# Two-layer conditioned backbone with gated feed-forwards, a convolution and an attention block

A Trainium2 kernel in Tile, and a series of changes to it. Each change is traced through the code, then its result is given.

The kernel keeps the activations feature-major in SBUF and runs feed-forward, gated convolution, feed-forward, then feed-forward, grouped-query attention and feed-forward, with a modulated norm before each block. Weights arrive by DMA as a fixed stream: `w_prep` loads an item into a "raw" slot, ScalarE and VectorE split it into high and low tiles ("wh", "wl", six slots each), and `mm3` adds three matmuls per product in PSUM. Each block works on two column groups; the norm of the second group is parked in `pending` and issued by `settle` inside the next block's first projections or, after the last block, at the end. TensorE and the SP queue keep program order through `ORDERED`, while ready work on the other engines may be reordered. Tile derives the semaphores from who reads and writes each tile, and a tile takes its slot at its first write.

## The inputs

The reference program's inputs, by name, type and shape:

~~~text
x: float32 [1, 512, 1024]
c: float32 [1, 1024]
ctx: float32 [1, 256, 1024]
c_ctx: float32 [1024]
ada_w: float32 [2, 1024, 9216]
ada_b: float32 [2, 9216]
norm_g: float32 [2, 3, 1024]
final_g: float32 [1024]
ffn_w_in: float32 [2, 2, 1024, 5632]
ffn_w_out: float32 [2, 2, 2816, 1024]
conv_w_in: float32 [1, 1024, 3072]
conv_w: float32 [1, 3, 1024]
conv_w_out: float32 [1, 1024, 1024]
attn_w_qkv: float32 [1, 1024, 1536]
attn_q_g: float32 [1, 128]
attn_k_g: float32 [1, 128]
attn_w_o: float32 [1, 1024, 1024]
~~~

## The kernel

This version passes the check below.

~~~python
import numpy as np
from contextlib import ExitStack, contextmanager
import concourse.bass as bass
import concourse.tile as tile
from concourse import mybir
from concourse._compat import with_exitstack
from concourse.masks import make_identity
F32 = mybir.dt.float32
F32R = mybir.dt.float32r
BF16 = mybir.dt.bfloat16
AF = mybir.ActivationFunctionType
ALU = mybir.AluOpType
AX = mybir.AxisListType
PSUM = bass.MemoryType.PSUM
P = 128
D = 1024
KC = D // P
F = 2816
FC = F // P
NL = 512
NX = 256
NT = NL + NX
HEADS = 8
KVH = 2
HD = 128
EPS = 1e-6
GRID_W = 64
ROPE_THETA = 10000.0
NF = HD // 4
FFN_PARTS = (5, 5, 4, 4, 4)
CONV_PARTS = (4, 4)
ATTN_PARTS = (4, 4)
LAT, CTX = 0, 1
BOTH = ((LAT, 0, NL), (CTX, NL, NX))
HALVES = ((LAT, 0, NL // 2), (LAT, NL // 2, NL // 2))
ORDERED = {mybir.EngineType.PE, mybir.EngineType.SP}
BOOT_ORDERED = {mybir.EngineType.DVE, mybir.EngineType.Activation}
EARLY = ((0, 4), (0, 5))
VECTORS = (("cvec", 2 * KC), ("ada_b", 18 * KC), ("norm_g", 6 * KC), ("final_g", KC), ("conv_w", 3 * KC), ("attn_q_g", 2), ("attn_k_g", 2))
LN_EXP = "natural_log_exp_and_others"
@with_exitstack
def backbone(ctx: ExitStack, tc: tile.TileContext, a: dict, out: bass.AP):
    nc = tc.nc
    act, dve, pe = nc.scalar, nc.vector, nc.tensor
    const = ctx.enter_context(tc.tile_pool(name="const", bufs=1))
    xp = ctx.enter_context(tc.tile_pool(name="xp", bufs=1))
    tmp = ctx.enter_context(tc.tile_pool(name="tmp", bufs=4))
    wp = ctx.enter_context(tc.tile_pool(name="wp", bufs=3))
    def ctile(name, shape, dt=F32):
        return const.tile(shape, dt, name=name, tag=name)
    bank = {}
    @contextmanager
    def psum(**tags):
        with ExitStack() as st:
            for tag, n in tags.items():
                pool = st.enter_context(tc.tile_pool(name=f"ps{tag}", bufs=n, space=PSUM))
                for t in tag:
                    bank[t] = pool, tag
            yield
    def ptile(name, shape=(P, 512)):
        pool, tag = bank[name]
        return pool.tile(list(shape), F32, name=f"ps_{name}", tag=tag)
    packed = ctile("packed", [P, sum(n for _, n in VECTORS)])
    nc.sync.dma_start(packed, a["vectors"])
    vec, at = {}, 0
    for name, n in VECTORS:
        vec[name] = packed[:, at : at + n]
        at += n
    cvec = vec["cvec"].rearrange("p (k v) -> p k v", v=2)
    ada_b = vec["ada_b"].rearrange("p (i m k) -> p i m k", i=2, k=KC)
    norm_g = vec["norm_g"].rearrange("p (i s k) -> p i s k", i=2, k=KC)
    fin_g = vec["final_g"]
    conv_k = vec["conv_w"].rearrange("p (w k) -> p w k", k=KC)
    q_g, k_g = vec["attn_q_g"], vec["attn_k_g"]
    ones_r = ctile("ones_r", [P, P], F32R)
    dve.memset(ones_r.bitcast(F32), 1.0)
    pick = ctile("pick", [P, 2 * HEADS], F32R)
    dve.memset(pick.bitcast(F32), 0.0)
    dve.memset(pick[:, HEADS : HEADS + 1].bitcast(F32), 1.0)
    ones_f = ctile("ones_f", [P, 1])
    dve.memset(ones_f, 1.0)
    ones_b = ctile("ones_b", [P, 1], BF16)
    dve.memset(ones_b, 1.0)
    eps_t = {}
    for dim in (D, HD):
        eps_t[dim] = ctile(f"eps{dim}", [P, 1])
        dve.memset(eps_t[dim], EPS * dim / P)
    ident = ctile("ident", [P, P])
    make_identity(nc, ident)
    mods = [ctile(f"mods{i}", [P, 9, KC, 2]) for i in range(2)]
    scl = ctile("scl", [P, KC, 2])
    gat = ctile("gat", [P, KC, 2])
    stream = []
    def out_items(w, k0, npart):
        per = 4 if 4 * npart <= 2 * KC else 2
        for m0 in range(0, KC, per):
            stream.append((w[:, m0 : m0 + per, k0 : k0 + npart, :], per, npart))
    def w_list():
        for i in range(2):
            for s in range(3):
                if s == 1 and i == 0:
                    j0 = 0
                    for npart in CONV_PARTS:
                        for j in range(j0, j0 + npart):
                            stream.append((a["conv_w_in"][j][:, 0:2], 2, KC))
                            stream.append((a["conv_w_in"][j][:, 2:3], 1, KC))
                        out_items(a["conv_w_out"], j0, npart)
                        j0 += npart
                elif s == 1:
                    for t in range(6):
                        stream.append((a["attn_w_qkv"][t], 2, KC))
                    for h0 in (0, 4):
                        out_items(a["attn_w_o"], h0, 4)
                else:
                    b = 2 * i + (s // 2)
                    f0 = 0
                    for npart in FFN_PARTS:
                        for f in range(f0, f0 + npart):
                            stream.append((a["ffn_w_in"][b, f], 2, KC))
                        out_items(a["ffn_w_out"][b], f0, npart)
                        f0 += npart
    w_list()
    prepped = []
    def w_prep(n):
        src, nu, kc = stream[n]
        raw = wp.tile([P, 2 * D], F32, name=f"raw{n}", tag="raw", bufs=2)
        raw = raw[:, : nu * kc * P].rearrange("p (u k c) -> p u k c", u=nu, c=P)
        nc.sync.dma_start(raw, src)
        units, todo = [], []
        cuts = [slice(0, 4), slice(4, 8)] if n == 0 else [slice(0, kc)]
        per = KC // kc
        for u0 in range(0, nu, per):
            w = min(per, nu - u0)
            th, tl = (wp.tile([P, D], F32R, name=f"w{z}{n}_{u0}", tag="w" + z, bufs=6) for z in "hl")
            th, tl = (t[:, : w * kc * P].rearrange("p (u k c) -> p u k c", u=w, c=P) for t in (th, tl))
            units += [(th[:, u], tl[:, u]) for u in range(w)]
            todo += [(th[:, :, ks], tl[:, :, ks], raw[:, u0 : u0 + w, ks]) for ks in cuts]
        prepped.append(units)
        for t in todo[:: len(cuts)]:
            split(*t)
        return [t for n, t in enumerate(todo) if n % len(cuts)]
    nused = [0]
    def w_ahead(k):
        while len(prepped) < min(nused[0] + k, len(stream)):
            w_prep(len(prepped))
    def w_get(ahead=2):
        w_ahead(ahead)
        units = prepped[nused[0]]
        prepped[nused[0]] = None
        nused[0] += 1
        return units
    def split(dsth, dstl, src):
        act.activation(dsth, src, AF.Copy)
        dve.tensor_tensor(out=dstl, in0=src, in1=dsth.bitcast(F32), op=ALU.subtract)
    silu_c = ctile("silu_c", [P, KC, 2])
    ada_tasks = []
    ada_done = set()
    def ada_setup():
        act.activation(silu_c, cvec, AF.Sigmoid)
        dve.tensor_mul(silu_c, silu_c, cvec)
    def ada_put(i, hm, src_ps, vs):
        ks = slice(4 * (hm % 2), 4 * (hm % 2) + 4)
        for v in vs:
            dve.tensor_tensor(out=mods[i][:, hm // 2, ks, v], in0=src_ps[:, :, v], in1=ada_b[:, i, hm // 2, ks], op=ALU.add)
        ada_done.add((i, hm))
    boot_slots = [0]
    def ada_load(gp, i, hm):
        loaded = []
        for k in range(KC):
            n = boot_slots[0] % 10
            boot_slots[0] += 1
            w = gp.tile([P, 512], F32, name=f"adw{hm}_{k}", tag=f"g{'hl'[n % 2]}{n // 2}")
            nc.sync.dma_start(w, a["ada_w"][i, hm, :, k, :])
            loaded.append(w)
        return loaded
    def ada_direct(i, hm, loaded):
        ps = ptile("B")
        for k, w in enumerate(loaded):
            pe.matmul(ps[:2, :], silu_c[:, k, :], w, start=(k == 0), stop=(k == KC - 1))
            yield
        row = tmp.tile([P, NL], F32, name=f"adr{hm}", tag="t")
        act.activation(row[:2, :512], ps[:2, :], AF.Copy)
        pt = ptile("S", (P, 4, 2))
        for j in range(4):
            pe.transpose(pt[:, j, :], row[:2, j * P : (j + 1) * P], ident[:2, :2])
        ada_put(i, hm, pt, range(2))
    def ada_add(acc, w, k, v, first):
        if first:
            dve.tensor_scalar_mul(acc, w, silu_c[:, k, v : v + 1])
        else:
            dve.scalar_tensor_tensor(out=acc, in0=w, scalar=silu_c[:, k, v : v + 1], in1=acc, op0=ALU.mult, op1=ALU.add)
    def ada_split(i, hm, loaded):
        acc = apool.tile([P, 2, 512], F32, name=f"acc{i}_{hm}", tag="acc")
        for v in range(2):
            for k, w in enumerate(loaded):
                ada_add(acc[:, v, :], w, k, v, k == 0)
                yield
            pt = ptile("S", (P, 4, 2))
            for j in range(4):
                pe.matmul(pt[:, j, v : v + 1], acc[:, v, j * P : (j + 1) * P], ones_f, start=True, stop=True)
            ada_put(i, hm, pt, [v])
            yield
    def ada_task(i, hm, nv):
        st = {}
        def step(q):
            def run():
                if q == 0:
                    st["acc"] = apool.tile([P, 2, 512], F32, name=f"acc{i}_{hm}", tag="acc")
                acc = st["acc"]
                w = apool.tile([P, 2, 512], F32, name=f"aw{i}_{hm}_{q}", tag="aw", bufs=2)
                (nc.sync if (i, hm) in EARLY else nc.scalar).dma_start(w, a["ada_w"][i, hm, :, 2 * q : 2 * q + 2, :])
                for k in range(2):
                    for v in range(nv):
                        ada_add(acc[:, v, :], w[:, k, :], 2 * q + k, v, q == 0 and k == 0)
            return run
        def cut(v):
            acc = st["acc"][:, v, :]
            st["pieces"] = []
            for n in range(3):
                pc = apool.tile([P, 512], BF16, name=f"pc{i}_{hm}_{v}_{n}", tag=f"pc{n}")
                st["pieces"].append(pc)
                act.activation(pc, acc, AF.Copy)
                if n < 2:
                    dve.tensor_tensor(out=acc, in0=acc, in1=pc, op=ALU.subtract)
        def fin(v):
            if v == 0:
                st["pt"] = ptile("S", (P, 4, 2))
            for j in range(4):
                for n, pc in enumerate(st["pieces"]):
                    pe.matmul(st["pt"][:, j, v : v + 1], pc[:, j * P : (j + 1) * P], ones_b, start=(n == 0), stop=(n == 2))
        steps = [(False, step(q)) for q in range(3)]
        steps.append((False, lambda: (step(3)(), cut(0))))
        if nv == 1:
            steps.append((True, lambda: (fin(0), ada_put(i, hm, st["pt"], range(1)))))
        else:
            steps.append((True, lambda: (fin(0), cut(1))))
            steps.append((True, lambda: (fin(1), ada_put(i, hm, st["pt"], range(2)))))
        return steps
    def bg(n=1):
        for q in range(n):
            if ada_tasks and not (q and ada_tasks[0][0]):
                ada_tasks.pop(0)[1]()
    def mod_groups(i, m):
        return 1 if (i == 1 and m >= 5) else 2
    def ada_need(i, m):
        while not {(i, 2 * m), (i, 2 * m + 1)} <= ada_done:
            ada_tasks.pop(0)[1]()
    x_lat = xp.tile([P, KC, NL], F32, name="xl", tag="xl")
    xl = [x_lat[:, m, :] for m in range(KC)]
    ssq = xp.tile([P, NT], F32, name="ssq", tag="ssq")
    xc = [xp.tile([P, NX], F32, name=f"xc{m}", tag=f"xc{m}") for m in range(KC)]
    hh, hl = [None] * KC, [None] * KC
    def xs(m, off, n):
        return xl[m][:, off : off + n] if off < NL else xc[m]
    def sq_add(m, off, n):
        sl = ssq[:, off : off + n]
        if m == 0:
            act.activation(sl, xs(m, off, n), AF.Square)
        else:
            t = tmp.tile([P, NL], F32, name="sq", tag="t")
            act.activation(t[:, :n], xs(m, off, n), AF.Square)
            dve.tensor_add(sl, sl, t[:, :n])
    def preload_ln_exp():
        tc.keep_in_program_order(act.preload_act_table_set(LN_EXP))
    def rsqrt(r, ps, rows, n, dim):
        y = tmp.tile([P, NL], F32, name="y", tag="t")[:rows, :n]
        act.activation(y, ps, AF.Ln, scale=1.0 / dim)
        act.activation(y, y, AF.Exp, scale=-0.5)
        dve.tensor_mul(r, y, y)
        dve.scalar_tensor_tensor(out=r, in0=ps, scalar=-0.5 / dim, in1=r, op0=ALU.mult, op1=ALU.mult)
        dve.scalar_tensor_tensor(out=r, in0=r, scalar=1.5, in1=y, op0=ALU.add, op1=ALU.mult)
    def parts_of(src, n, dim):
        th = tmp.tile([P, NL], F32R, name="th", tag="th", bufs=1)[:, :n]
        tl = tmp.tile([P, NL], F32R, name="tl", tag="tl", bufs=1)[:, :n]
        act.activation(th, src, AF.Identity, bias=eps_t[dim])
        dve.scalar_tensor_tensor(out=tl, in0=src, scalar=eps_t[dim], in1=th.bitcast(F32), op0=ALU.add, op1=ALU.subtract)
        return th, tl
    def rstd_of(th, tl, n, dim, r):
        ps = ptile("S")[:, :n]
        pe.matmul(ps, ones_r, th, start=True, stop=False)
        pe.matmul(ps, ones_r, tl, start=False, stop=True)
        rsqrt(r, ps, P, n, dim)
    def scale_vec(i, s, ks=slice(0, KC)):
        for v in range(mod_groups(i, 3 * s + 1)):
            dve.scalar_tensor_tensor(out=scl[:, ks, v], in0=mods[i][:, 3 * s + 1, ks, v], scalar=1.0, in1=norm_g[:, i, s, ks], op0=ALU.add, op1=ALU.mult)
    def gate_vec(i, s, half):
        ada_need(i, 3 * s + 2)
        nv = mod_groups(i, 3 * s + 2)
        dve.tensor_scalar_mul(gat[:, :, :nv], mods[i][:, 3 * s + 2, :, :nv], 0.5 if half else 1.0)
    def norm_parts(grp):
        v, off, n = grp
        return parts_of(ssq[:, off : off + n], n, D)
    def norm_rstd(grp, th, tl):
        v, off, n = grp
        r = tmp.tile([P, NL], F32, name="r", tag="r", bufs=2)[:, :n]
        rstd_of(th, tl, n, D, r)
        return r
    def scaled(grp, r, m):
        v, off, n = grp
        t = tmp.tile([P, NL], F32, name="t", tag="t")[:, :n]
        dve.scalar_tensor_tensor(out=t, in0=xs(m, off, n), scalar=scl[:, m, v : v + 1], in1=r, op0=ALU.mult, op1=ALU.mult)
        return t
    def norm_mod(i, s, grp, r, ks=range(KC), ts={}):
        v, off, n = grp
        def low(m, t, hs):
            dve.scalar_tensor_tensor(out=hl[m][:, off : off + n], in0=t, scalar=mods[i][:, 3 * s, m, v : v + 1], in1=hs.bitcast(F32), op0=ALU.add, op1=ALU.subtract)
        late = None
        for m in ks:
            if off == 0:
                if m % 2 == 0:
                    pair = xp.tile([P, 2, NT], F32R, name=f"h{m // 2}", tag=f"h{m // 2}")
                    hh[m], hh[m + 1] = pair[:, 0, :], pair[:, 1, :]
                hl[m] = xp.tile([P, NT], F32R, name=f"hl{m}", tag=f"hl{m}")
            t = ts.get(m)
            if t is None:
                t = scaled(grp, r, m)
            hs = hh[m][:, off : off + n]
            act.activation(hs, t, AF.Identity, bias=mods[i][:, 3 * s, m, v : v + 1])
            if late:
                low(*late)
            late = m, t, hs
        low(*late)
    def mm3(ps, wh, wl, xh, xl, first, last):
        pe.matmul(ps, wh, xh, start=first, stop=False)
        pe.matmul(ps, wh, xl, start=False, stop=False)
        pe.matmul(ps, wl, xh, start=False, stop=last)
    def banks(grp, count, own=False):
        v, off, n = grp
        got = []
        tag = "A" if off == 0 else "B"
        if n == 512 or own:
            return [ptile(tag) for _ in range(count)]
        for c in range(0, count, 2):
            t = ptile(tag, (P, 2, 256))
            got += [t[:, 0, :], t[:, 1, :]][: count - c]
        return got
    def project(grp, units, ps, interleave=False, mid=None, hooks={}):
        v, off, n = grp
        up = list(zip(units, ps))
        order = interleave(up) if callable(interleave) else [(k, q) for k in range(KC) for q in up] if interleave else [(k, q) for q in up for k in range(KC)]
        for q, (k, ((wh, wl), p)) in enumerate(order):
            hook = hooks.get(q, mid if 2 * q == len(order) else None)
            if hook:
                hook()
            mm3(p[:, :n], wh[:, k, :], wl[:, k, :], hh[k][:, off : off + n], hl[k][:, off : off + n], k == 0, k == KC - 1)
    pending = []
    results = []
    gates = []
    def settle():
        if pending:
            pending.pop(0)()
    def out_steps(groups, gh, gl, npart, after):
        def run(grp, m0, units):
            v, off, n = grp
            ps = banks(grp, 2)
            for (wh, wl), p in zip(units, ps):
                for f in range(npart):
                    mm3(p[:, :n], wh[:, f, :], wl[:, f, :], gh[f][:, off : off + n], gl[f][:, off : off + n], f == 0, f == npart - 1)
            if gates:
                gates.pop()()
            for u, p in enumerate(ps):
                x = xs(m0 + u, off, n)
                dve.scalar_tensor_tensor(out=x, in0=p[:, :n], scalar=gat[:, m0 + u, v : v + 1], in1=x, op0=ALU.mult, op1=ALU.add)
        held = []
        m0 = 0
        while m0 < KC:
            units = w_get()
            for u0 in range(0, len(units), 2):
                run(groups[0], m0 + u0, units[u0 : u0 + 2])
                if after:
                    held.append((m0 + u0, units[u0 : u0 + 2]))
                    sq_add(m0 + u0, *groups[0][1:])
                    sq_add(m0 + u0 + 1, *groups[0][1:])
                yield
            if not after:
                for u0 in range(0, len(units), 2):
                    run(groups[1], m0 + u0, units[u0 : u0 + 2])
                    yield
            m0 += len(units)
            if after and m0 * 2 == KC:
                preload_ln_exp()
        if after:
            parts = norm_parts(groups[0])
            for m0, units in held[:2]:
                run(groups[1], m0, units)
            after(groups[0], parts)
            for m0, units in held[2:]:
                run(groups[1], m0, units)
                if after is final:
                    for m in range(m0 - 4 if m0 == 4 else m0, m0 + 2):
                        sq_add(m, *groups[1][1:])
            def squares():
                if after is not final:
                    for m in range(KC):
                        sq_add(m, *groups[1][1:])
                pending.append(lambda parts=norm_parts(groups[1]): after(groups[1], parts))
            pending.append(squares)
    def out_phase(*args):
        for _ in out_steps(*args):
            pass
    def gated(gp, count, name):
        return ([gp.tile([P, NT], F32R, name=f"{name}{z}{f}", tag=f"g{z}{f}") for f in range(count)] for z in "hl")
    def ffn(gp, i, s, groups, after, boot=None):
        gh, gl = gated(gp, max(FFN_PARTS), "g")
        def tail(grp, f, ps, pinned=False):
            v, off, n = grp
            t = tmp.tile([P, NL], F32, name="sg", tag="t")[:, :n]
            sig = act.activation(t, ps[0][:, :n], AF.Sigmoid)
            if pinned:
                tc.keep_in_program_order(sig)
            dve.tensor_mul(t, t, ps[0][:, :n])
            dve.tensor_mul(t, t, ps[1][:, :n])
            split(gh[f][:, off : off + n], gl[f][:, off : off + n], t)
        def first(lat, cxt):
            units = [w_get(1), w_get(1)]
            ps = [banks(lat, 2), banks(lat, 2)]
            halves = lambda up: [(k, q) for ks, us in ((0, (0, 2)), (0, (2, 4)), (4, (0, 4))) for k in range(ks, ks + 4) for q in up[slice(*us)]]
            project(lat, units[0] + units[1], ps[0] + ps[1], interleave=halves, hooks={q: boot for q in range(11)})
            units.append(w_get(1))
            boot()
            ps.append([ptile("B"), ptile("B")])
            project(lat, units[2], ps[2], hooks={4: boot, 10: boot})
            for c in (2, 0, 1):
                tail(lat, c, ps[c])
            boot()
            for c in range(3):
                ps = banks(cxt, 2)
                project(cxt, units[c], ps)
                bg()
                tail(cxt, c, ps)
        for pi, npart in enumerate(FFN_PARTS):
            f = 0
            if boot and pi == 0:
                first(*groups)
                f = 3
            while f < npart:
                cnt = 2 if (pi == 0 and f == 0) else 1
                units = [w_get() for _ in range(cnt)]
                rate = 2 if (i, s, pi) == (0, 0, 0) else 1
                for grp in groups:
                    if cnt == 2:
                        ps = [banks(grp, 2, own=True) for c in range(cnt)] if grp is groups[0] else []
                        for c in range(cnt):
                            if grp is not groups[0]:
                                ps.append(banks(grp, 2))
                            project(grp, units[c], ps[c], interleave=(c == 0 and grp is groups[0]), mid=settle if c else None)
                            if rate == 2:
                                bg()
                            if grp is groups[0]:
                                settle() if c == 0 else None
                            else:
                                tail(grp, f + c, ps[c])
                    else:
                        ps = [banks(grp, 2)]
                        project(grp, units[0][:1], ps[0][:1])
                        if grp is groups[0]:
                            bg(rate)
                        project(grp, units[0][1:], ps[0][1:])
                        bg(rate)
                        tail(grp, f, ps[0])
                    if cnt == 2 and grp is groups[0]:
                        for c in range(cnt):
                            tail(grp, f + c, ps[c], pinned=True)
                f += cnt
            if pi == 0:
                gates.append(lambda: gate_vec(i, s, True))
            out_phase(groups, gh, gl, npart, after if pi == len(FFN_PARTS) - 1 else None)
    def conv(gp, i, s, groups, after):
        gh, gl = gated(gp, max(CONV_PARTS), "z")
        def head(grp, ps):
            v, off, n = grp
            u = gp.tile([P, NL + 2], F32, name="u", tag="u", bufs=2)
            dve.memset(u[:, 0:1], 0.0)
            dve.memset(u[:, n + 1 : n + 2], 0.0)
            t = tmp.tile([P, NL], F32, name="cv", tag="t")[:, :n]
            act.activation(t, ps[0][:, :n], AF.Copy)
            dve.tensor_mul(u[:, 1 : n + 1], t, ps[1][:, :n])
            return u
        def tail(grp, j, jj, u, p):
            v, off, n = grp
            y = tmp.tile([P, NL], F32, name="cy", tag="t")[:, :n]
            dve.tensor_scalar_mul(y, u[:, 0:n], conv_k[:, 0, j : j + 1])
            dve.scalar_tensor_tensor(out=y, in0=u[:, 1 : n + 1], scalar=conv_k[:, 1, j : j + 1], in1=y, op0=ALU.mult, op1=ALU.add)
            dve.scalar_tensor_tensor(out=y, in0=u[:, 2 : n + 2], scalar=conv_k[:, 2, j : j + 1], in1=y, op0=ALU.mult, op1=ALU.add)
            dve.tensor_mul(y, y, p[:, :n])
            split(gh[jj][:, off : off + n], gl[jj][:, off : off + n], y)
        j = 0
        for pi, npart in enumerate(CONV_PARTS):
            for jj in range(npart):
                first = pi == 0 and jj == 0
                cv = w_get()
                bb = w_get()
                us = {}
                for grp in groups:
                    ps = banks(grp, 2, own=first)
                    project(grp, cv, ps, interleave=first)
                    settle()
                    us[grp] = head(grp, ps)
                    bg(2)
                    ps = banks(grp, 1)
                    project(grp, bb, ps, mid=settle)
                    tail(grp, j, jj, us[grp], ps[0])
                j += 1
            if pi == 0:
                gates.append(lambda: gate_vec(i, s, False))
            out_phase(groups, gh, gl, npart, after if pi == 1 else None)
    def attention(gp, i, s, after):
        isq = HD ** -0.5
        kh, kl = ([gp.tile([P, NT], F32R, name=f"k{z}{g}", tag=f"k{z}{g}") for g in range(KVH)] for z in "hl")
        vh, vl = ([gp.tile([P, 6, HD], F32R, name=f"v{z}{g}", tag=f"v{z}{g}") for g in range(KVH)] for z in "hl")
        qf = [gp.tile([P, NL], F32, name=f"qf{h}", tag=f"qf{h}") for h in range(HEADS)]
        rq = gp.tile([P, 4, HEADS], F32, name="rq", tag="rq")
        nrq = gp.tile([P, 4, HEADS], F32, name="nrq", tag="nrq")
        with tc.tile_pool(name="rope", bufs=1) as rp, psum(A=4, B=2, S=1, Q=1):
            rope_c = rp.tile([P, NL], F32, name="rope_c", tag="rope_c")
            nc.sync.dma_start(rope_c, a["rope_c"])
            rope_s = rp.tile([P, NL], F32, name="rope_s", tag="rope_s")
            nc.sync.dma_start(rope_s, a["rope_s"])
            pq = ptile("Q", (HEADS, NL))
            def turned(dst, p, g, n):
                w = tmp.tile([P, NL], F32, name="hw", tag="t")[:, :n]
                for b in range(4):
                    act.activation(w[32 * b : 32 * b + 32], p[32 * (b ^ 1) : 32 * (b ^ 1) + 32], AF.Copy)
                dve.scalar_tensor_tensor(out=dst, in0=p, scalar=g[:, 0:1], in1=rope_c, op0=ALU.mult, op1=ALU.mult)
                dve.scalar_tensor_tensor(out=w, in0=w, scalar=g[:, 1:2], in1=rope_s, op0=ALU.mult, op1=ALU.mult)
                dve.tensor_add(dst, dst, w)
            def k_head(p, u, grp):
                v, off, n = grp
                t = tmp.tile([P, NL], F32, name="hs", tag="t")[:, :n]
                act.activation(t, p, AF.Square)
                parts = parts_of(t, n, HD)
                q = tmp.tile([P, NL], F32, name="hq", tag="r", bufs=2)[:, :n]
                if v == LAT:
                    turned(q, p, k_g, n)
                else:
                    dve.tensor_scalar_mul(q, p, k_g[:, 0:1])
                def post():
                    r = tmp.tile([P, NL], F32, name="hr", tag="t")[:, :n]
                    rstd_of(*parts, n, HD, r)
                    dve.tensor_mul(q, q, r)
                    split(kh[u][:, off : off + n], kl[u][:, off : off + n], q)
                return post
            def q_head(p, h):
                t = tmp.tile([P, NL], F32, name="hs", tag="t")
                act.activation(t, p, AF.Square)
                th, tl = parts_of(t, NL, HD)
                turned(qf[h], p, q_g, NL)
                def post():
                    pe.matmul(pq, pick[:, HEADS - h : 2 * HEADS - h], th, start=(h == 0), stop=False)
                    pe.matmul(pq, pick[:, HEADS - h : 2 * HEADS - h], tl, start=False, stop=(h == HEADS - 1))
                return post
            lat, cxt = BOTH
            heads = []
            def next_head():
                return heads.pop(0)() if heads else None
            def q_project(h, mid):
                ps = banks(lat, 1)
                project(lat, wq[h % 2 : h % 2 + 1], ps, mid=mid)
                heads.append(lambda: q_head(ps[0], h))
            def k_project(grp, mid):
                ps = banks(grp, 2, own=(grp is lat))
                project(grp, wk, ps, interleave=(grp is lat), mid=mid)
                heads.extend(lambda u=u: k_head(ps[u][:, : grp[2]], u, grp) for u in range(KVH))
            wk, wq = w_get(), w_get()
            k_project(lat, None)
            settle()
            q_project(0, settle)
            q_project(1, next_head())
            k_project(cxt, next_head())
            for h in range(2, HEADS):
                if h % 2 == 0:
                    wq = w_get()
                q_project(h, next_head())
            wv = w_get()
            w_ahead(1)
            for sc in range(6):
                post = next_head()
                p = ptile("B", (P, 2, 256))[:, 0, :]
                ts = slice(sc * P, (sc + 1) * P)
                for k in range(KC):
                    if post and k == KC // 2:
                        post()
                    wvh, wvl = (t[:, 2 * (k % 4) : 2 * (k % 4) + 2, :] for t in wv[k // 4])
                    pe.matmul(p, hh[k][:, ts], wvh, start=(k == 0), stop=False)
                    pe.matmul(p, hl[k][:, ts], wvh, start=False, stop=False)
                    pe.matmul(p, hh[k][:, ts], wvl, start=False, stop=(k == KC - 1))
                for g in range(KVH):
                    pg = p[:, g * HD : (g + 1) * HD]
                    act.activation(vh[g][:, sc, :], pg, AF.Copy)
                    dve.tensor_tensor(out=vl[g][:, sc, :], in0=pg, in1=vh[g][:, sc, :].bitcast(F32), op=ALU.subtract)
                if sc == 3:
                    r8 = tmp.tile([P, NL], F32, name="r8", tag="r", bufs=2)[:HEADS, :]
                    rsqrt(r8, pq, HEADS, NL, HD)
            pt = ptile("S", (P, 4, HEADS))
            for b in range(4):
                pe.transpose(pt[:, b, :], r8[:, b * P : (b + 1) * P], ident[:HEADS, :HEADS])
            dve.tensor_scalar_mul(rq, pt, isq)
            dve.tensor_scalar_mul(nrq, pt, -isq)
        def o_tiles(g):
            if g == 0:
                ts = [xp.tile([P, NT], F32R, name=f"oa{f}", tag=f"hl{f}") for f in range(8)]
            else:
                ts = [gp.tile([P, NL], F32R, name=f"ob{f}", tag=f"qf{f}") for f in range(4)]
                ts += [gp.tile([P, NT], F32R, name=f"oc{t}", tag=t) for t in ("kh0", "kl0", "vh0", "vl0")]
            return [t[:, :NL] for t in ts[:4]], [t[:, :NL] for t in ts[4:]]
        with tc.tile_pool(name="core", bufs=2) as cp, psum(C=2, O=1), ExitStack() as more:
            more.enter_context(psum(T=3))
            gates.append(lambda: gate_vec(i, s, False))
            st = {}
            def scores(h, blk):
                g = h // 4
                if blk == 0:
                    qh = tmp.tile([P, NL], F32R, name="qh", tag="r", bufs=2)
                    ql = tmp.tile([P, NL], F32R, name="ql", tag=("th", "tl")[h % 2], bufs=1)
                    split(qh, ql, qf[h])
                    st[h] = qh, ql
                qh, ql = st[h]
                qs = slice(blk * P, (blk + 1) * P)
                sc = ptile("C", (P, 1024))[:, :NT]
                for off, n in ((0, NL), (NL, NX)):
                    p = sc[:, off : off + n]
                    pe.matmul(p, qh[:, qs], kh[g][:, off : off + n], start=True, stop=False)
                    pe.matmul(p, qh[:, qs], kl[g][:, off : off + n], start=False, stop=False)
                    pe.matmul(p, ql[:, qs], kh[g][:, off : off + n], start=False, stop=True)
                sm = tmp.tile([P, 4], F32, name="sm", tag="st", bufs=4)
                dve.reduce_max(sm[:, 0:1], sc, axis=AX.X)
                dve.tensor_mul(sm[:, 1:2], sm[:, 0:1], nrq[:, blk, h : h + 1])
                pr = cp.tile([P, NT], F32, name="pr", tag="pr")
                act.activation(pr, sc, AF.Exp, bias=sm[:, 1:2], scale=rq[:, blk, h : h + 1], accum_out=sm[:, 2:3])
                dve.reciprocal(sm[:, 3:4], sm[:, 2:3])
                if blk % 2:
                    act.activation(pr, pr, AF.Copy, scale=sm[:, 3:4])
                else:
                    dve.tensor_scalar_mul(pr, pr, sm[:, 3:4])
                return pr
            def turn(h, blk, pr):
                half, qq = divmod(blk, 2)
                if qq == 0:
                    st["p"] = [xp.tile([P, 6, 2 * P], F32R, name=f"p{z}", tag=f"h{2 * half + z}") for z in range(2)]
                ph, pl = st["p"]
                for c0 in (0, 3):
                    pt = ptile("T", (P, 4, P))[:, :3, :]
                    for c in range(3):
                        pe.transpose(pt[:, c, :], pr[:, (c0 + c) * P : (c0 + c + 1) * P], ident)
                    at = slice(c0, c0 + 3), slice(qq * P, (qq + 1) * P)
                    split(ph[:, *at], pl[:, *at], pt)
                return ph, pl
            def values(h, half, ph, pl):
                g = h // 4
                if half == 0:
                    st["po"] = ptile("O", (P, 2, 2 * P))
                    if h % 4 == 0:
                        st["o"] = o_tiles(g)
                p = st["po"][:, half, :]
                for c in range(6):
                    mm3(p, vh[g][:, c, :], vl[g][:, c, :], ph[:, c, :], pl[:, c, :], c == 0, c == 5)
                hs = slice(half * 2 * P, (half + 1) * 2 * P)
                oh, ol = st["o"]
                split(oh[h % 4][:, hs], ol[h % 4][:, hs], p)
            blocks = [(h, blk) for h in range(HEADS) for blk in range(4)]
            ready = [scores(*blocks[0]), scores(*blocks[1])]
            late = None
            filler = iter(())
            for n, (h, blk) in enumerate(blocks):
                if n + 2 < len(blocks):
                    ready.append(scores(*blocks[n + 2]))
                p = turn(h, blk, ready[n])
                ready[n] = None
                if late:
                    values(*late)
                    if late[:2] == (3, 1):
                        more.close()
                        more.enter_context(psum(T=2, AB=1))
                        filler = out_steps(HALVES, *st["o"], 4, None)
                    late = None
                elif n > 16:
                    next(filler, None)
                if blk % 2:
                    late = (h, blk // 2, *p)
            values(*late)
            for _ in filler:
                pass
            oh, ol = st["o"]
        with psum(A=4, B=3, S=1):
            out_phase(HALVES, oh, ol, 4, after)
    def final(grp, parts):
        v, off, n = grp
        r = norm_rstd(grp, *parts)
        def scaled():
            for m in range(KC):
                x = xs(m, off, n)
                dve.scalar_tensor_tensor(out=x, in0=x, scalar=fin_g[:, m : m + 1], in1=r, op0=ALU.mult, op1=ALU.mult)
                if m % 2:
                    pair = out[m - 1 : m + 1, :, off : off + n].rearrange("m p n -> p m n")
                    nc.sync.dma_start(pair, x_lat[:, m - 1 : m + 1, off : off + n])
        results.append(scaled)
    for i in range(2):
        for hm in range(18):
            if i or hm > 3:
                ada_tasks.extend(ada_task(i, hm, mod_groups(i, hm // 2)))
    def then(i, s):
        def go(grp, parts):
            if grp[1] == 0:
                ada_need(i, 3 * s)
                ada_need(i, 3 * s + 1)
                scale_vec(i, s)
            norm_mod(i, s, grp, norm_rstd(grp, *parts))
        return go
    with tc.tile_pool(name="apool", bufs=1) as apool, tc.tile_pool(name="g0", bufs=1) as gp, psum(A=4, B=3, S=1):
        lat, cxt = BOTH
        boot_order = ctx.enter_context(ExitStack())
        boot_order.enter_context(tc.manual_schedule(engines=BOOT_ORDERED))
        ada_setup()
        scale = ada_direct(0, 2, ada_load(gp, 0, 2))
        for _ in range(KC):
            next(scale)
        for m in range(KC):
            nc.sync.dma_start(xl[m], a["x"][m, :, :NL])
        preload_ln_exp()
        shift = ada_direct(0, 0, ada_load(gp, 0, 0))
        for _ in range(3):
            next(shift)
        for m in range(KC):
            sq_add(m, 0, NL)
        parts = norm_parts(lat)
        r = norm_rstd(lat, *parts)
        for _ in range(3):
            next(shift)
        next(scale, None)
        for _ in range(2):
            next(shift)
        scale_vec(0, 0, slice(0, 4))
        ts = {m: scaled(lat, r, m) for m in range(2)}
        next(shift, None)
        rest = w_prep(0)
        norm_mod(0, 0, lat, r, range(2), ts)
        for t in rest:
            split(*t)
        norm_mod(0, 0, lat, r, range(2, 4))
        def boot_steps():
            scale = ada_direct(0, 3, ada_load(gp, 0, 3))
            shift = ada_load(gp, 0, 1)
            for m in range(KC):
                nc.sync.dma_start(xc[m], a["x"][m, :, NL:])
            for _ in range(KC):
                next(scale)
                yield
            shift = ada_split(0, 1, shift)
            for _ in range(KC):
                next(shift)
            next(scale, None)
            scale_vec(0, 0, slice(4, 8))
            for _ in range(2):
                yield
            next(shift)
            norm_mod(0, 0, lat, r, range(4, 8))
            yield
            for m in range(KC):
                sq_add(m, NL, NX)
                next(shift)
            parts = norm_parts(cxt)
            yield
            rx = norm_rstd(cxt, *parts)
            yield
            next(shift)
            norm_mod(0, 0, cxt, rx)
            yield
            boot_order.close()
        steps = boot_steps()
        boot = lambda: next(steps, None)
        ffn(gp, 0, 0, BOTH, then(0, 1), boot)
        conv(gp, 0, 1, BOTH, then(0, 2))
        ffn(gp, 0, 2, BOTH, then(1, 0))
        ffn(gp, 1, 0, BOTH, then(1, 1))
        bg(len(ada_tasks))
    with tc.tile_pool(name="g1", bufs=1) as gp:
        attention(gp, 1, 1, then(1, 2))
    with tc.tile_pool(name="g2", bufs=1) as gp, psum(A=4, B=3, S=1):
        ffn(gp, 1, 2, HALVES, final)
        settle()
        settle()
        for scaled in results:
            scaled()
def _rope_tables():
    t = np.arange(NL)
    row = (t // GRID_W).astype(np.float32)
    col = (t % GRID_W).astype(np.float32)
    inv = (np.float32(ROPE_THETA) ** (-np.arange(NF, dtype=np.float32) / np.float32(NF))).astype(np.float32)
    c = np.empty((P, NL), np.float32)
    s = np.empty((P, NL), np.float32)
    for ax, pos in enumerate((row, col)):
        ang = inv[:, None] * pos[None, :]
        for half in range(2):
            sl = slice(64 * ax + 32 * half, 64 * ax + 32 * half + 32)
            c[sl] = np.cos(ang)
            s[sl] = np.sin(ang) if half else -np.sin(ang)
    return c, s
def _layout(i):
    def arr(name):
        return np.asarray(i[name])
    def vec(v):
        return v.reshape(*v.shape[:-1], KC, P)
    o = {}
    xt = np.concatenate([arr("x")[0], arr("ctx")[0]], axis=0).T
    o["x"] = xt.reshape(KC, P, NT)
    o["cvec"] = np.stack([vec(arr("c")[0]).T, vec(arr("c_ctx")).T], axis=-1)
    o["ada_w"] = arr("ada_w").reshape(2, KC, P, 18, 512).transpose(0, 3, 2, 1, 4)
    o["ada_b"] = arr("ada_b").reshape(2, 9, KC, P).transpose(3, 0, 1, 2)
    o["norm_g"] = vec(arr("norm_g")).transpose(3, 0, 1, 2)
    o["final_g"] = vec(arr("final_g")).T
    o["ffn_w_in"] = arr("ffn_w_in").reshape(4, KC, P, 2, FC, P).transpose(0, 4, 2, 3, 1, 5)
    o["ffn_w_out"] = arr("ffn_w_out").reshape(4, FC, P, KC, P).transpose(0, 2, 3, 1, 4)
    w = arr("conv_w_in")[0].reshape(KC, P, 3, KC, P).transpose(3, 1, 2, 0, 4)
    o["conv_w_in"] = w[:, :, [1, 2, 0]]
    o["conv_w"] = vec(arr("conv_w")[0]).transpose(2, 0, 1)
    o["conv_w_out"] = arr("conv_w_out")[0].reshape(KC, P, KC, P).transpose(1, 2, 0, 3)
    w = arr("attn_w_qkv")[0].reshape(KC, P, 6, 2, P)
    qk = w.transpose(2, 1, 3, 0, 4)
    v = w[:, :, 5].transpose(1, 0, 2, 3).reshape(1, P, 2, KC, P)
    o["attn_w_qkv"] = np.concatenate([qk[4:5], qk[0:4], v], axis=0)
    for n in ("attn_q_g", "attn_k_g"):
        g = arr(n)[0].reshape(2, 2, NF)
        o[n] = np.stack([g.reshape(P), g[:, ::-1].reshape(P)], axis=1)
    o["attn_w_o"] = arr("attn_w_o")[0].reshape(KC, P, KC, P).transpose(1, 2, 0, 3)
    o["rope_c"], o["rope_s"] = _rope_tables()
    o["vectors"] = np.concatenate([o.pop(n).reshape(P, -1) for n, _ in VECTORS], axis=1)
    return {k: np.ascontiguousarray(v, dtype=np.float32) for k, v in o.items()}
def kernel(**inputs):
    import concourse.bacc as _bacc
    import concourse.tile as _tile
    from concourse.bass_utils import run_bass_kernel_spmd as _run
    nc = _bacc.Bacc("TRN2", target_bir_lowering=False, num_devices=1)
    arrays, args = {}, {}
    for name, v in _layout(inputs).items():
        arrays[f"in_{name}"] = v
        args[name] = nc.dram_tensor(f"in_{name}", v.shape, F32, kind="ExternalInput").ap()
    out = nc.dram_tensor("out_0", (KC, P, NL), F32, kind="ExternalOutput").ap()
    with _tile.TileContext(nc) as tc, tc.manual_schedule(engines=ORDERED):
        backbone(tc, args, out)
    r = _run(nc, [arrays], core_ids=[0])
    got = r.results[0]["out_0"]
    return np.ascontiguousarray(got.reshape(D, NL).T)[None]
~~~

## The check

Each version is built for the chip and then run in the instruction-level simulator with its race detector on. The run must end, and the outputs must be finite and agree with the reference within bounds. A version can fail by a data race (a PSUM bank conflict among them), a semaphore race, a deadlock, NaN or inf, wrong values, a read of memory that it has not written, or a refusal by the build. The simulator fills memory that was never written with NaN and refuses most reads of bytes that still belong to an earlier tile. Tile gives a tile its slot at its first write; tiles of one tag take their slots in the order in which the code first writes them, while other ready work may be reordered; a deadlock over slots is found when the kernel is built.

## Change 1, to the kernel above

~~~diff
--- before.py
+++ after.py
@@ -551,30 +551,44 @@
                 return post
             lat, cxt = BOTH
             heads = []
-            def next_head():
-                return heads.pop(0)() if heads else None
-            def q_project(h, mid):
-                ps = banks(lat, 1)
-                project(lat, wq[h % 2 : h % 2 + 1], ps, mid=mid)
-                heads.append(lambda: q_head(ps[0], h))
-            def k_project(grp, mid):
+            def behind(n):
+                work = {}
+                def step(j):
+                    if j:
+                        work["post"]()
+                    if j < n:
+                        work["post"] = heads.pop(0)()
+                if n:
+                    step(0)
+                return {3 * j + 2 * (n == 1): lambda j=j: step(j) for j in range(1, n + 1)}
+            def q_project(h, n, tag="A"):
+                p = ptile(tag)
+                project(lat, wq[h % 2 : h % 2 + 1], [p], hooks=behind(n))
+                heads.append(lambda: q_head(p, h))
+            def k_project(grp, n):
                 ps = banks(grp, 2, own=(grp is lat))
-                project(grp, wk, ps, interleave=(grp is lat), mid=mid)
+                project(grp, wk, ps, interleave=(grp is lat), hooks=behind(n))
                 heads.extend(lambda u=u: k_head(ps[u][:, : grp[2]], u, grp) for u in range(KVH))
             wk, wq = w_get(), w_get()
-            k_project(lat, None)
+            nc.sync.dma_start(rope_c, a["rope_c"])
+            nc.sync.dma_start(rope_s, a["rope_s"])
+            k_project(lat, 0)
             settle()
-            q_project(0, settle)
-            q_project(1, next_head())
-            k_project(cxt, next_head())
-            for h in range(2, HEADS):
+            q_project(0, 0)
+            settle()
+            q_project(1, 0)
+            wq = w_get(1)
+            q_project(2, 0, "B")
+            k_project(cxt, 1)
+            w_ahead(1)
+            for h in range(3, HEADS):
                 if h % 2 == 0:
                     wq = w_get()
-                q_project(h, next_head())
+                q_project(h, 2 if 4 <= h < 7 else 1)
             wv = w_get()
             w_ahead(1)
             for sc in range(6):
-                post = next_head()
+                post = heads.pop(0)() if heads else None
                 p = ptile("B", (P, 2, 256))[:, 0, :]
                 ts = slice(sc * P, (sc + 1) * P)
                 for k in range(KC):
~~~

The change reorders the q and k projections in attention, replaces next_head with hooks from behind, moves q_project(2) to tag "B", and issues the rope_c and rope_s loads a second time. Two things are to be checked: whether each "A" and "B" tile is read by its head before its slot is needed again, and whether the tiles of wk stay held until k_project(cxt, 1) has read them.

`psum(A=4, B=2, S=1, Q=1)` gives four "A" and two "B" slots. `k_project(lat, 0)` fills two "A" tiles, `q_project(0, 0)` and `q_project(1, 0)` the other two; `q_project(2, 0, "B")` and `k_project(cxt, 1)` fill the "B" slots. `behind(1)` in the latter issues the first `k_head`, so the fifth "A" tile, at h = 3, finds a slot already read. Heads 4 to 7 reuse the slots of k1, q0, q1 and q3, whose heads are issued at h = 3, 4, 4 and 6. The first two `sc` tiles reuse the slots of q2 (h = 5) and the context k (h = 5 and 6). Each post precedes the next head, so `th` and `tl` recycle.

Each `attn_w_qkv` item takes two of six "wh" and two of six "wl" slots. After `wk, wq = w_get(), w_get()` three items fill them. `w_get(1)` finds its item prepared, so no weight tile is requested before `k_project(cxt, 1)` is issued; `w_ahead(1)` follows it. The second rope pair stores the same values, ahead of every `turned`.

Verdict: it passes the check.

Result: the version passed the check.

## Change 2, to the kernel above

~~~diff
--- before.py
+++ after.py
@@ -350,10 +350,12 @@
         if pending:
             pending.pop(0)()
     def out_steps(groups, gh, gl, npart, after):
-        def run(grp, m0, units):
+        def run(grp, m0, units, between=None):
             v, off, n = grp
             ps = banks(grp, 2)
-            for (wh, wl), p in zip(units, ps):
+            for u, ((wh, wl), p) in enumerate(zip(units, ps)):
+                if between and u:
+                    between()
                 for f in range(npart):
                     mm3(p[:, :n], wh[:, f, :], wl[:, f, :], gh[f][:, off : off + n], gl[f][:, off : off + n], f == 0, f == npart - 1)
             if gates:
@@ -381,9 +383,8 @@
                 preload_ln_exp()
         if after:
             parts = norm_parts(groups[0])
-            for m0, units in held[:2]:
-                run(groups[1], m0, units)
-            after(groups[0], parts)
+            run(groups[1], *held[0])
+            run(groups[1], *held[1], lambda: after(groups[0], parts))
             for m0, units in held[2:]:
                 run(groups[1], m0, units)
                 if after is final:
~~~

The change gives run a between callback, so that after(groups[0], parts) is issued between the two units of held[1] and no longer behind both. Two things are to be checked: whether both sums of the PSUM tile that held[1] fills survive the work placed between their matmul groups, and whether all readers of the old h and hl tiles come before norm_mod writes the new ones.

For `groups[1]` n is 256, so `banks(grp, 2)` returns the two halves of one "B" bank. The first unit of `held[1]` closes its sum at `f == npart - 1` before `between()` is called. `after` puts its two `rstd_of` matmuls into `ptile("S")`, another bank, and `ada_need` work lands in "S" too. The second unit then starts in the other half; as the Trainium skill's page "PSUM — Partial Sum Buffer" states, a starting matmul clears the bank's written bits and not its data. Nothing adds to the first half any more, so both sums reach the two `dve.scalar_tensor_tensor` updates whole.

`norm_mod` over `groups[0]` takes new tiles on tags `h0` to `h3` and `hl0` to `hl7`. The old holders are read by `project`, and in attention also by the `sc` loop, `values` and the filler; all of these are issued before this step. The matmuls still to come read only `gh` and `gl`. `parts` needs only the squares of `groups[0]`, and the updates write the columns of `groups[1]`, so no wait runs backwards.

Verdict: it passes the check.

Result: the version passed the check.

## Change 3, to the kernel above

~~~diff
--- before.py
+++ after.py
@@ -434,7 +434,7 @@
                 first(*groups)
                 f = 3
             while f < npart:
-                cnt = 2 if (pi == 0 and f == 0) else 1
+                cnt = (3 if groups is HALVES else 2) if (pi == 0 and f == 0) else 1
                 units = [w_get() for _ in range(cnt)]
                 rate = 2 if (i, s, pi) == (0, 0, 0) else 1
                 for grp in groups:
~~~

The change sets cnt to 3 in place of 2 for the first pass of ffn over HALVES, and leaves the rest of the loop as it was. Two things are to be checked: whether every fetched unit is projected so that gh and gl are written before out_phase reads them, and whether settle empties pending before project reads the second half of hh and hl.

With cnt = 3 the test `if cnt == 2:` is false, so the else branch runs. It projects `units[0]` alone, calls `tail(grp, f, ps[0])` for f = 0, and `f += cnt` moves on to 3. Chunks 1 and 2 are fetched and never projected, yet `out_phase` with npart = 5 reads `gh[1]` and `gh[2]`. That is one fault; its reads stand behind both groups' projections in TensorE's program order.

Attention's `out_phase` leaves `squares` in `pending`. Both `settle` uses in this loop sit in the skipped branch, so neither pending step runs before `project` for `groups[1]`, which reads `hh[0][:, 256:512]`. The new `h0` tile has only columns 0 to 255 of that half written, by `norm_mod` over `groups[0]`.

Its slot belonged before to the `p0` tile of `turn`, `[P, 6, 2 * P]`, 1536 floats, the same extent as `[P, 2, NT]`. The first matmul of `groups[1]` therefore reads bytes that still belong to `p0`. On a chip the old attention weights would be multiplied in.

Verdict: it reads memory that it has not written, or goes out of bounds.

Result: the version read memory that it had not written, or went out of bounds.

~~~text
RuntimeError: Attempt to read data for sbuf tensor h0_19601 (id: 1759) accessed memory that's potentially conflicting with
  - p0_19186 (line 639, id: 1732)
~~~

## Change 4, on top of change 1

~~~diff
--- before.py
+++ after.py
@@ -33,7 +33,7 @@
 LAT, CTX = 0, 1
 BOTH = ((LAT, 0, NL), (CTX, NL, NX))
 HALVES = ((LAT, 0, NL // 2), (LAT, NL // 2, NL // 2))
-ORDERED = {mybir.EngineType.PE, mybir.EngineType.SP}
+ORDERED = {mybir.EngineType.PE, mybir.EngineType.SP, mybir.EngineType.Activation}
 BOOT_ORDERED = {mybir.EngineType.DVE, mybir.EngineType.Activation}
 EARLY = ((0, 4), (0, 5))
 VECTORS = (("cvec", 2 * KC), ("ada_b", 18 * KC), ("norm_g", 6 * KC), ("final_g", KC), ("conv_w", 3 * KC), ("attn_q_g", 2), ("attn_k_g", 2))
@@ -350,10 +350,12 @@
         if pending:
             pending.pop(0)()
     def out_steps(groups, gh, gl, npart, after):
-        def run(grp, m0, units):
+        def run(grp, m0, units, between=None):
             v, off, n = grp
             ps = banks(grp, 2)
-            for (wh, wl), p in zip(units, ps):
+            for u, ((wh, wl), p) in enumerate(zip(units, ps)):
+                if between and u:
+                    between()
                 for f in range(npart):
                     mm3(p[:, :n], wh[:, f, :], wl[:, f, :], gh[f][:, off : off + n], gl[f][:, off : off + n], f == 0, f == npart - 1)
             if gates:
@@ -381,9 +383,8 @@
                 preload_ln_exp()
         if after:
             parts = norm_parts(groups[0])
-            for m0, units in held[:2]:
-                run(groups[1], m0, units)
-            after(groups[0], parts)
+            run(groups[1], *held[0])
+            run(groups[1], *held[1], lambda: after(groups[0], parts))
             for m0, units in held[2:]:
                 run(groups[1], m0, units)
                 if after is final:
@@ -434,20 +435,20 @@
                 first(*groups)
                 f = 3
             while f < npart:
-                cnt = 2 if (pi == 0 and f == 0) else 1
+                cnt = (3 if groups is HALVES else 2) if (pi == 0 and f == 0) else 1
                 units = [w_get() for _ in range(cnt)]
                 rate = 2 if (i, s, pi) == (0, 0, 0) else 1
                 for grp in groups:
-                    if cnt == 2:
-                        ps = [banks(grp, 2, own=True) for c in range(cnt)] if grp is groups[0] else []
+                    if cnt > 1:
+                        ps = [banks(grp, 2, own=(c < 4 - cnt)) for c in range(cnt)] if grp is groups[0] else []
                         for c in range(cnt):
                             if grp is not groups[0]:
                                 ps.append(banks(grp, 2))
-                            project(grp, units[c], ps[c], interleave=(c == 0 and grp is groups[0]), mid=settle if c else None)
+                            project(grp, units[c], ps[c], interleave=(c == 0 and grp is groups[0]), mid=settle if cnt == 2 and c else None)
                             if rate == 2:
                                 bg()
                             if grp is groups[0]:
-                                settle() if c == 0 else None
+                                settle() if c < cnt - 1 else None
                             else:
                                 tail(grp, f + c, ps[c])
                     else:
@@ -458,7 +459,7 @@
                         project(grp, units[0][1:], ps[0][1:])
                         bg(rate)
                         tail(grp, f, ps[0])
-                    if cnt == 2 and grp is groups[0]:
+                    if cnt > 1 and grp is groups[0]:
                         for c in range(cnt):
                             tail(grp, f + c, ps[c], pinned=True)
                 f += cnt
@@ -513,9 +514,7 @@
         nrq = gp.tile([P, 4, HEADS], F32, name="nrq", tag="nrq")
         with tc.tile_pool(name="rope", bufs=1) as rp, psum(A=4, B=2, S=1, Q=1):
             rope_c = rp.tile([P, NL], F32, name="rope_c", tag="rope_c")
-            nc.sync.dma_start(rope_c, a["rope_c"])
             rope_s = rp.tile([P, NL], F32, name="rope_s", tag="rope_s")
-            nc.sync.dma_start(rope_s, a["rope_s"])
             pq = ptile("Q", (HEADS, NL))
             def turned(dst, p, g, n):
                 w = tmp.tile([P, NL], F32, name="hw", tag="t")[:, :n]
~~~

The change adds Activation to ORDERED, moves after between the units of held[1], projects three chunks at once over HALVES, and drops the earlier pair of rope loads. Two things are to be checked: whether each w_prep activation waiting for a "wh" slot stands behind all Activation work that frees that slot, and whether the three chunks' banks fit the four "A" slots.

Each `ffn_w_in` item takes two of six "wh" slots. Over `HALVES`, three calls of `w_get()` prepare one item beyond the third, so the fourth item's `act.activation(dsth, src, AF.Copy)` is issued before the first `project`. The first three items hold all six slots until `project` has read them for `groups[1]` as well. The `settle` calls stand behind c = 0 and c = 1, so their Square, Identity, Ln and Exp activations follow that Copy, and with Activation in `ORDERED` they cannot pass it.

The circle closes there. The Copy waits for a "wh" slot. The slot waits for the `groups[1]` projections. TensorE, also in order, stands before them at `pe.matmul(ps, ones_r, th, start=True, stop=False)` of the second `settle`. That `th` comes from activations queued behind the Copy. None of the four can move.

The banks do fit: `own=(c < 4 - cnt)` holds for c = 0 only, which takes two "A" tiles, and c = 1 and c = 2 take one shared tile each, four in all. The build finds the weight slots deadlocked.

Verdict: it deadlocks.

Result: the version deadlocked.

~~~text
DeadlockException: Deadlock detected!
Tile wh141_0_19747 (needed by I-19751, InstActivation from kernel.py::153) is waiting for a slot of tag 'wh' of pool 'wp' (bufs=6); all of that tag's slots are held by wh138_0_19458, wh138_1_19460, wh139_0_19727, wh139_1_19729, wh140_0_19737, wh140_1_19739.
Tile raw143_20274 (needed by I-20275, InstDMACopy from kernel.py::128) is waiting for a slot of tag 'raw' of pool 'wp' (bufs=2); all of that tag's slots are held by raw141_19745, raw142_20154.
If the tiles on a line above must be live at the same time, raise bufs= for their tag or give some of them another tag.
  line 851, in kernel: with _tile.TileContext(nc) as tc, tc.manual_schedule(engines=ORDERED):
~~~

## Change 5, on top of change 2

~~~diff
--- before.py
+++ after.py
@@ -33,7 +33,7 @@
 LAT, CTX = 0, 1
 BOTH = ((LAT, 0, NL), (CTX, NL, NX))
 HALVES = ((LAT, 0, NL // 2), (LAT, NL // 2, NL // 2))
-ORDERED = {mybir.EngineType.PE, mybir.EngineType.SP}
+ORDERED = {mybir.EngineType.PE, mybir.EngineType.SP, mybir.EngineType.DVE}
 BOOT_ORDERED = {mybir.EngineType.DVE, mybir.EngineType.Activation}
 EARLY = ((0, 4), (0, 5))
 VECTORS = (("cvec", 2 * KC), ("ada_b", 18 * KC), ("norm_g", 6 * KC), ("final_g", KC), ("conv_w", 3 * KC), ("attn_q_g", 2), ("attn_k_g", 2))
@@ -383,8 +383,9 @@
                 preload_ln_exp()
         if after:
             parts = norm_parts(groups[0])
-            run(groups[1], *held[0])
-            run(groups[1], *held[1], lambda: after(groups[0], parts))
+            for m0, units in held[:2]:
+                run(groups[1], m0, units)
+            after(groups[0], parts)
             for m0, units in held[2:]:
                 run(groups[1], m0, units)
                 if after is final:
~~~

The change adds DVE to ORDERED and calls after(groups[0], parts) behind both runs of held[:2] again, leaving the between parameter unused. Two things are to be checked: whether each w_prep subtraction waiting for a "wl" slot follows all DVE work that frees that slot, and whether reciprocal in scores can finish without split work queued behind it in turn.

An item takes at most two of the six "wl" slots, and `w_get()` prepares one item beyond the one it returns. At that moment at most two items have reads still to be issued: a pair fetched together with cnt = 2, `cv` and `bb`, `wk` and `wq`, or the two items behind `held`. With the new one that makes at most three items and six slots. `first` uses `w_get(1)` and holds three items. The slots that a subtraction takes thus come from older items, whose matmuls over both groups, and the VectorE work feeding them, are issued earlier. No `settle` behind the subtraction is needed.

In `scores(n + 2)` the reciprocal waits for Exp, and Exp for the "pr" slot of block n, one of two. `turn` of block n frees it with transposes into two "T" tiles. Those of block n - 1 are emptied by splits ahead of the reciprocal, so two "T" slots are free in turn, both under T=3 and under T=2. The splits of block n come behind the reciprocal, but the transposes do not wait for them.

Verdict: it passes the check.

Result: the version passed the check.

## Change 6, on top of change 1

~~~diff
--- before.py
+++ after.py
@@ -34,6 +34,7 @@
 BOTH = ((LAT, 0, NL), (CTX, NL, NX))
 HALVES = ((LAT, 0, NL // 2), (LAT, NL // 2, NL // 2))
 ORDERED = {mybir.EngineType.PE, mybir.EngineType.SP}
+CHAIN_ORDERED = {mybir.EngineType.DVE}
 BOOT_ORDERED = {mybir.EngineType.DVE, mybir.EngineType.Activation}
 EARLY = ((0, 4), (0, 5))
 VECTORS = (("cvec", 2 * KC), ("ada_b", 18 * KC), ("norm_g", 6 * KC), ("final_g", KC), ("conv_w", 3 * KC), ("attn_q_g", 2), ("attn_k_g", 2))
@@ -350,10 +351,12 @@
         if pending:
             pending.pop(0)()
     def out_steps(groups, gh, gl, npart, after):
-        def run(grp, m0, units):
+        def run(grp, m0, units, between=None):
             v, off, n = grp
             ps = banks(grp, 2)
-            for (wh, wl), p in zip(units, ps):
+            for u, ((wh, wl), p) in enumerate(zip(units, ps)):
+                if between and u:
+                    between()
                 for f in range(npart):
                     mm3(p[:, :n], wh[:, f, :], wl[:, f, :], gh[f][:, off : off + n], gl[f][:, off : off + n], f == 0, f == npart - 1)
             if gates:
@@ -381,9 +384,8 @@
                 preload_ln_exp()
         if after:
             parts = norm_parts(groups[0])
-            for m0, units in held[:2]:
-                run(groups[1], m0, units)
-            after(groups[0], parts)
+            run(groups[1], *held[0])
+            run(groups[1], *held[1], lambda: after(groups[0], parts))
             for m0, units in held[2:]:
                 run(groups[1], m0, units)
                 if after is final:
@@ -434,20 +436,20 @@
                 first(*groups)
                 f = 3
             while f < npart:
-                cnt = 2 if (pi == 0 and f == 0) else 1
+                cnt = (3 if groups is HALVES else 2) if (pi == 0 and f == 0) else 1
                 units = [w_get() for _ in range(cnt)]
                 rate = 2 if (i, s, pi) == (0, 0, 0) else 1
                 for grp in groups:
-                    if cnt == 2:
-                        ps = [banks(grp, 2, own=True) for c in range(cnt)] if grp is groups[0] else []
+                    if cnt > 1:
+                        ps = [banks(grp, 2, own=(c < 4 - cnt)) for c in range(cnt)] if grp is groups[0] else []
                         for c in range(cnt):
                             if grp is not groups[0]:
                                 ps.append(banks(grp, 2))
-                            project(grp, units[c], ps[c], interleave=(c == 0 and grp is groups[0]), mid=settle if c else None)
+                            project(grp, units[c], ps[c], interleave=(c == 0 and grp is groups[0]), mid=settle if cnt == 2 and c else None)
                             if rate == 2:
                                 bg()
                             if grp is groups[0]:
-                                settle() if c == 0 else None
+                                settle() if c < cnt - 1 else None
                             else:
                                 tail(grp, f + c, ps[c])
                     else:
@@ -458,7 +460,7 @@
                         project(grp, units[0][1:], ps[0][1:])
                         bg(rate)
                         tail(grp, f, ps[0])
-                    if cnt == 2 and grp is groups[0]:
+                    if cnt > 1 and grp is groups[0]:
                         for c in range(cnt):
                             tail(grp, f + c, ps[c], pinned=True)
                 f += cnt
@@ -513,9 +515,7 @@
         nrq = gp.tile([P, 4, HEADS], F32, name="nrq", tag="nrq")
         with tc.tile_pool(name="rope", bufs=1) as rp, psum(A=4, B=2, S=1, Q=1):
             rope_c = rp.tile([P, NL], F32, name="rope_c", tag="rope_c")
-            nc.sync.dma_start(rope_c, a["rope_c"])
             rope_s = rp.tile([P, NL], F32, name="rope_s", tag="rope_s")
-            nc.sync.dma_start(rope_s, a["rope_s"])
             pq = ptile("Q", (HEADS, NL))
             def turned(dst, p, g, n):
                 w = tmp.tile([P, NL], F32, name="hw", tag="t")[:, :n]
~~~

The change defines CHAIN_ORDERED without using it, moves after between the units of held[1], projects three chunks at once over HALVES, and drops the earlier pair of rope loads. Two things are to be checked: whether the settle work can proceed while the fourth weight item waits for "wh" and "wl" slots, and whether the three chunks' banks fit the four "A" slots.

Three calls of `w_get()` over `HALVES` also prepare a fourth item. The first three hold all six "wh" and "wl" slots until `project` has read them for both groups, so its split waits. `ORDERED` names PE and SP alone, and `CHAIN_ORDERED` is passed to no call, so ready ScalarE and VectorE work may go ahead of that split. The two `settle` calls use tags `t`, `th`, `tl`, `r` and bank "S", write columns 256 to 511 of existing `hh` and `hl` tiles, and issue no DMA. They finish, the `groups[1]` projections run and free the slots. TensorE reads the fourth item only at f = 3, behind them.

`own=(c < 4 - cnt)` holds for c = 0: two "A" tiles, needed because that projection interleaves its sums. c = 1 and c = 2 take one shared tile each, four in all. They are not interleaved, so the first half is complete when the second starts; by the Trainium skill's "PSUM — Partial Sum Buffer" a start clears bits, not data. `groups[1]` takes three "B" tiles, and B is 3. With `cnt > 1` all three tails of `groups[0]` run.

Verdict: it passes the check.

Result: the version passed the check.

## Change 7, on top of change 5

~~~diff
--- before.py
+++ after.py
@@ -33,7 +33,7 @@
 LAT, CTX = 0, 1
 BOTH = ((LAT, 0, NL), (CTX, NL, NX))
 HALVES = ((LAT, 0, NL // 2), (LAT, NL // 2, NL // 2))
-ORDERED = {mybir.EngineType.PE, mybir.EngineType.SP, mybir.EngineType.DVE}
+ORDERED = {mybir.EngineType.PE, mybir.EngineType.SP}
 BOOT_ORDERED = {mybir.EngineType.DVE, mybir.EngineType.Activation}
 EARLY = ((0, 4), (0, 5))
 VECTORS = (("cvec", 2 * KC), ("ada_b", 18 * KC), ("norm_g", 6 * KC), ("final_g", KC), ("conv_w", 3 * KC), ("attn_q_g", 2), ("attn_k_g", 2))
@@ -436,16 +436,16 @@
                 first(*groups)
                 f = 3
             while f < npart:
-                cnt = 2 if (pi == 0 and f == 0) else 1
+                cnt = (3 if groups is HALVES else 2) if (pi == 0 and f == 0) else 1
                 units = [w_get() for _ in range(cnt)]
                 rate = 2 if (i, s, pi) == (0, 0, 0) else 1
                 for grp in groups:
-                    if cnt == 2:
-                        ps = [banks(grp, 2, own=True) for c in range(cnt)] if grp is groups[0] else []
+                    if cnt > 1:
+                        ps = [banks(grp, 2, own=(c < 4 - cnt)) for c in range(cnt)] if grp is groups[0] else []
                         for c in range(cnt):
                             if grp is not groups[0]:
                                 ps.append(banks(grp, 2))
-                            project(grp, units[c], ps[c], interleave=(c == 0 and grp is groups[0]), mid=settle if c else None)
+                            project(grp, units[c], ps[c], interleave=(c == 0 and grp is groups[0]), mid=settle if cnt == 2 and c else None)
                             if rate == 2:
                                 bg()
                             if grp is groups[0]:
~~~

The change takes DVE out of ORDERED, sets cnt to 3 over HALVES, and adapts the branch condition, own and mid to that count. Two things are to be checked: whether tail runs for groups[0] on all three chunks before out_phase reads gh and gl, and whether both pending steps are settled before project reads hh and hl for groups[1].

`if cnt == 2 and grp is groups[0]:` still guards the tails of `groups[0]`. With cnt = 3 it is false, so columns 0 to 255 of `gh` and `gl` for chunks 0 to 2 are not written before the first `out_phase` of this `ffn` reads them. That fault shows only when the kernel runs.

`mid=settle if cnt == 2 and c else None` yields None, and `settle() if c == 0 else None` runs once. That call runs `squares`: `norm_parts(groups[1])` writes `th` and `tl`, one slot each, and appends `after` to `pending`. The `rstd_of` matmuls that read them are issued only by the `settle()` behind the whole `ffn`. So `groups[1]` is also projected from unwritten columns of `hh` and `hl`.

In the last part `parts = norm_parts(groups[0])` needs the `th` slot for `final`. The slot waits for the old tile's matmul. TensorE keeps program order, and the matmul of `final` that reads the new `th` stands ahead of that old one. The new `th` waits for the old matmul, which waits behind the reader of the new `th`. Slot deadlocks are found at build, before any bad read.

Verdict: it deadlocks.

Result: the version deadlocked.

~~~text
DeadlockException: Deadlock detected!
Tile th_23596 (needed by I-23598, InstActivation from kernel.py::275) is waiting for a slot of tag 'th' (without tag= or offset=, a tile's tag is its name) of pool 'tmp' (bufs=1); all of that tag's slots are held by th_19829.
If the tiles on a line above must be live at the same time, raise bufs= for their tag or give some of them another tag.
  line 840, in kernel: with _tile.TileContext(nc) as tc, tc.manual_schedule(engines=ORDERED):
~~~
